# A change to a kernel

A Trainium2 kernel in raw Bass. Each change is traced through the code before it is run; then its result is given, and at the end why.

## The inputs

From the reference program:

~~~python
D_MODEL = 2048
BATCH = 1
SEQ = 256
DEPTH = 2
EPS = 1e-6
M_WIDTH = D_MODEL // 4
M_HEAD_DIM = 128
M_HEADS = M_WIDTH // M_HEAD_DIM
M_CHUNK = 128
M_CONV = 4
S_WIDTH = D_MODEL // 4
S_GROUP = 16
S_GROUPS = S_WIDTH // S_GROUP
S_STATE = 64
S_DT_MIN = 0.001
S_DT_MAX = 0.1
N_WIDTH = D_MODEL - M_WIDTH - S_WIDTH
N_HEAD_DIM = 128
N_HEADS = N_WIDTH // N_HEAD_DIM
N_KV_HEADS = N_HEADS // 4
CMP_BLOCK = 32
CMP_STRIDE = 16
CMP_HIDDEN = N_HEAD_DIM
SLC_BLOCK = 64
SLC_TOPK = 16
WINDOW = 512
Q_BLOCK = 128
ROPE_THETA = 10000.0
NEG_INF = -1e30
FORCED_SCORE = 1e9
D_FF = ((8 * D_MODEL // 3 + 127) // 128) * 128
FFN_CONV = 3
PROJ_SIZES = (2 * M_WIDTH, M_WIDTH, M_WIDTH, M_HEADS, M_HEADS, S_WIDTH, N_WIDTH, 6 * N_KV_HEADS * N_HEAD_DIM, 3 * N_HEADS)
D_PROJ = 4 * M_WIDTH + 2 * M_HEADS + S_WIDTH + N_WIDTH + 6 * N_KV_HEADS * N_HEAD_DIM + 3 * N_HEADS
kernel_name = "hybrid_mlstm_s5_nsa_trunk"
~~~

The reference program's inputs, by name, type and shape:

~~~text
x: float32 [1, 256, 2048]
c: float32 [1, 2048]
positions: int32 [1, 256]
w_ada: float32 [2, 2048, 12288]
b_ada: float32 [2, 12288]
g_pre_mix: float32 [2, 2048]
g_post_mix: float32 [2, 2048]
g_pre_ffn: float32 [2, 2048]
g_post_ffn: float32 [2, 2048]
w_in: float32 [2, 2048, 5152]
w_out: float32 [2, 2048, 2048]
m_conv_w: float32 [2, 4, 1024]
m_conv_b: float32 [2, 1024]
m_i_bias: float32 [2, 4]
m_f_bias: float32 [2, 4]
m_norm_g: float32 [2, 4, 128]
s_lam_re: float32 [2, 32, 64]
s_lam_im: float32 [2, 32, 64]
s_log_dt: float32 [2, 32]
s_b_re: float32 [2, 32, 64, 16]
s_b_im: float32 [2, 32, 64, 16]
s_c_re: float32 [2, 32, 16, 64]
s_c_im: float32 [2, 32, 16, 64]
s_d: float32 [2, 512]
s_w_glu: float32 [2, 512, 512]
s_b_glu: float32 [2, 512]
n_cmp_pos: float32 [2, 2, 32, 128]
n_cmp_w1: float32 [2, 2, 4096, 128]
n_cmp_w2: float32 [2, 2, 128, 128]
f_w_up: float32 [2, 2048, 11008]
f_conv_w: float32 [2, 3, 5504]
f_conv_b: float32 [2, 5504]
f_w_down: float32 [2, 5504, 2048]
~~~

## The kernel

This version passes the check below. Parts that the changes do not touch are left out, as marked.

~~~python
import numpy as np
import concourse.bass as bass
from concourse import mybir
from concourse.alu_op_type import AluOpType as ALU
from contextlib import ExitStack
F32 = mybir.dt.float32
F32R = mybir.dt.float32r
I32 = mybir.dt.int32
ACT = mybir.ActivationFunctionType
AX = mybir.AxisListType
P = 128
D, SEQ, DEPTH = 2048, 256, 2
EPS = 1e-6
KT = D // P
TT = SEQ // P
# ... lines 16 to 45 left out
SPLIT = 4
AHEAD = SPLIT
XN_PARTS = 4
HEAD_UNITS, HEAD_SLOTS = 4, 6
HT, HW = 12, 4
HG = HT // HW
# ... lines 52 to 76 left out
ORDER = (*range(T_U, T_Q), *range(T_KV, T_QK), GATES, *range(T_Q, T_KV), *range(T_QK, NPROJ), *range(T_U))
NT = len(ORDER)
N_KV, N_G, N_Q, N_QK, N_V = (ORDER.index(t) for t in (T_KV, GATES, T_Q, T_QK, T_V))
K_OUT = (*range(8, KT), *range(4, 8), *range(4))
R_CMP, R_IN, R_OUT, R_GLU = 0, N_CMP, N_CMP + 4, N_CMP + 10
NRAW = R_GLU + 2
CMP_TILE, IN_TILE, OUT_TILE, GLU_TILE, MB_TILE = 10, 18, 22, 32, 35
CMP_AT = ([HT + 2 + i // 2 for i in range(N_CMP)], [CMP_TILE + i for i in range(N_CMP)])
def _ring_places(l):
    tile = CMP_AT[l] + [IN_TILE + i for i in range(4)] + [OUT_TILE + i for i in range(6)] + [GLU_TILE + i for i in range(2)]
    split, raw, at = [], [], 0
    for c in range(S_OUT):
        split.append(at)
        at += 1
        for n in range(NRAW):
            if min(2 * tile[n] + 4, S_OUT - 1) == c:
                raw.append(at)
                at += 1
    return split, raw, -(-at // RING) * RING
RING_SPLIT, RING_RAW = ([_ring_places(l)[i] for l in range(DEPTH)] for i in range(2))
RING_OUT = _ring_places(0)[2]
RING_USED = sorted(RING_SPLIT[0] + RING_RAW[0])
assert RING_USED == sorted(RING_SPLIT[1] + RING_RAW[1])
RING_IN = [sum(1 for q in RING_USED if q % RING == s) for s in range(RING)]
RING_LAYER = [n + CYCLES for n in RING_IN]
def ring_place(l, c):
    return RING_SPLIT[l][c] if c < S_OUT else RING_OUT + c - S_OUT
def ring_count(l, at):
    s = at % RING
    n = sum(1 for q in RING_USED if q % RING == s and q <= at) if at < RING_OUT else RING_IN[s] + (at - RING_OUT) // RING + 1
    return (l * RING_LAYER[s] + n) * 16
UC = 1
UNITS = 6 * D // UC
UCH = KT
AW = 1024
AU = 6 * D // AW
UG = AW // P
ACH = AW * D // (P * AW)
ASLOT = 4
U_IN, N_IN = (4, 20), (4, 0)
# ... lines 117 to 127 stand in the diff
                  ("log_dt", ST), ("f_conv_w", 3 * FT), ("f_conv_b", FT), ("i_bias", 1), ("f_bias", 1),
                  ("cmp_pos", 2 * CB), ("s_b_re", ST * SC), ("s_b_im", ST * SC), ("s_c_re", ST * SC),
                  ("s_c_im", ST * SC), ("s_d", UT), ("cmp_w2", 2 * P)):
    A_OFF[_name] = (_o, _w)
    _o += _w
A_W = _o
GAINS = 4 * KT
K_OFF, _o = {}, 0
for _name, _w in (("ident", P), ("ones", P), ("inv_freq", 1), ("half_pi", 1), ("quarter", 1), ("eps", 1), ("magic", 1),
                  ("rot", P), ("mask", 2 * P), ("mask_t", P), ("cmp_mask", TT * NC), ("cmp_valid", TT * NC),
                  ("sel", MH * P), ("steps", SEQ)):
    K_OFF[_name] = (_o, _w)
    _o += _w
K_W = _o
K_FIRST = K_OFF["rot"][0]
def trunk(nc, x, c_cols, pos, consts, aux_d, ada_d, ada_b, glu_d, stream, out):
    with ExitStack() as ctx:
        def sb(name, shape, dt=F32):
            return ctx.enter_context(nc.sbuf_tensor(name, shape, dt))
        xs = sb("xs", [P, TT, D])
        at_xs = nc.sbuf_base - TT * D * 4
        side = nc.alloc_sbuf_tensor_at("side", [P, TT * D], F32, offset=at_xs, align_bytes=32)
        scratch = sb("scratch", [P, 2 * KT * SEQ])
        at = nc.sbuf_base - 2 * KT * SEQ * 4
        hT = nc.alloc_sbuf_tensor_at("hT", [P, KT, 2, SEQ], F32R, offset=at, align_bytes=32)
        hT_hi, hT_lo = hT[:, :, 0, :], hT[:, :, 1, :]
        mix = sb("mix", [P, NMIX, SEQ])
        ring = sb("ring", [P, RING, CH])
        w_hi = sb("w_hi", [P, SPLIT, CH], F32R)
        at_hi = nc.sbuf_base - SPLIT * CH * 4
        ada_hi = nc.alloc_sbuf_tensor_at("ada_hi", [P, SPLIT * CH], F32, offset=at_hi, align_bytes=32)
        w_lo = sb("w_lo", [P, SPLIT, CH], F32R)
        at_lo = nc.sbuf_base - SPLIT * CH * 4
        ada_lo = nc.alloc_sbuf_tensor_at("ada_lo", [P, SPLIT * CH], F32, offset=at_lo, align_bytes=32)
        x_hi = sb("x_hi", [P, 2, SEQ], F32R)
# ... lines 163 to 168 left out
        ada_w = sb("ada_w", [P, ASLOT, AW])
# ... lines 170 to 184 left out
        stat = sb("stat", [P, 8])
# ... lines 186 to 191 left out
        gates_t = sb("gates_t", [P, TT, 3 * NH])
        gt_d = nc.dram_tensor("gate_rows", (DEPTH, 2, D), F32).ap()
        x_d = nc.dram_tensor("x_kept", (P, TT, D), F32).ap()
# ... lines 195 to 205 left out
        class Signal:
            def __init__(self, name, per_layer=None):
                self.sem = ctx.enter_context(nc.semaphore(name))
# ... lines 209 to 214 left out
            def wait(self, eng, l, k):
                eng.wait_ge(self.sem, l * self.per_layer + k)
# ... lines 217 to 224 left out
        ada_full = [sem(f"ada_full{s}") for s in range(ASLOT)]
        out_done = [sem(f"out_done{t}") for t in range(TT)]
        w_used = sem("w_used")
        x_kept, x_back = sem("x_kept"), sem("x_back")
        x_root = sem("x_root")
# ... lines 230 to 243 left out
        rstd = Signal("rstd", 8)
# ... lines 245 to 257 left out
        in_ev = Signal("in_ev", NT)
# ... lines 259 to 277 left out
        ITEMS = [(g, qt, kind) for g in range(NKV) for qt in range(TT) for kind in range(3)]
# ... lines 279 to 281 left out
        ns_y = Signal("ns_y", NKV * TT)
# ... lines 283 to 311 left out
        xn = mix[:, 0:KT, :].rearrange("p a b -> p (a b)").rearrange("p (t d) -> p t d", t=TT)
        o_gated = mix[:, KT:2 * KT, :].rearrange("p a b -> p (a b)").rearrange("p (t d) -> p t d", t=TT)
# ... lines 314 to 330 left out
        def head_tile(l, n):
            return (n // 2, n % 2 * SEQ) if l == 0 and n < HT else (n % 2, 0)
# ... lines 333 to 379 left out
        def _(sp):
# ... lines 381 to 383 left out
            def load(l, at, src):
# ... lines 385 to 388 left out
                elif before:
                    q = before[-1]
                    if q in RING_RAW[l]:
                        raw_used.wait(sp, l, RING_RAW[l].index(q) + 1)
                    elif l == 0 and RING_SPLIT[l].index(q) < 2 * HT - HG:
                        sp.wait_ge(head_used, RING_SPLIT[l].index(q) + 1)
                    elif l == 0 and RING_SPLIT[l].index(q) < 2 * HT:
                        sp.wait_ge(w_used, 2 * HW * (RING_SPLIT[l].index(q) % HG + 1))
                    else:
                        sp.wait_ge(raw_free, l * NS + RING_SPLIT[l].index(q) + 1)
# ... lines 399 to 403 left out
                if l == 0 and at in RING_SPLIT[l][0:2 * HT]:
# ... lines 405 to 424 left out
            for l in range(DEPTH):
                for c in range(S_OUT):
                    t = ORDER[c // 2]
                    load(l, RING_SPLIT[l][c], head_src(c) if l == 0 and c < 2 * HT else
                         stream[l * CHUNKS + (C_GATES if t == GATES else (t - T_U) % NPROJ * 2) + c % 2, :, :])
                    if l and c == RING - 1:
                        for t in range(TT):
# ... lines 432 to 450 left out
            for t in range(TT):
                x_ready.wait(sp, DEPTH - 1, 3 + t)
                sp.dma_start(out[0, t * P:(t + 1) * P, :], xs[:, t, :]).then_inc(out_done[t], 16)
            for t in range(TT):
                sp.wait_ge(out_done[t], 16)
        @block.gpsimd
        def _(pool):
            def wait(sem_, value):
                value = value if isinstance(value, int) else pool.to_reg(value)
                pool.wait_ge(c_in, 16)
                pool.wait_ge(sem_, value)
            def unit(u):
                if not isinstance(u, int):
                    u = nc.s_assert_within(u, 0, DEPTH * AU - 1)
                for j in range(ACH):
                    s = j % ASLOT
                    wait(ada_step, ACH * u + (j - ASLOT + 1))
# ... lines 468 to 481 left out
            for l in range(DEPTH):
                rc = rope_c[:, :].unsqueeze(1).to_broadcast([P, 2, SEQ])
                rs = rope_s[:, :].unsqueeze(1).to_broadcast([P, 2, SEQ])
                def rope(n):
                    t = ROPE_TILES[n]
                    x2 = mix[:, t:t + 2, :]
                    in_ev.wait(pool, l, ORDER.index(t + 1) + 1)
                    pool.tensor_tensor(rp_buf(n), rp_buf(n), rs, ALU.mult)
                    rp_t.by(pool.tensor_tensor(x2, x2, rc, ALU.mult))
                    rp_t.wait(pool, l, n + 1)
                    rp_d.by(pool.tensor_tensor(x2, x2, rp_buf(n), ALU.add))
                def blocks(kv):
                    if kv:
                        in_ev.wait(pool, l, N_KV + 4)
                    else:
                        rp_d.wait(pool, l, 1)
                    pool.memset(blk_all[:, kv, :, 2 * NC:CW], 0.0)
                    for h in range(NKV):
                        x3 = mix[:, (T_KC, T_VC)[kv] + h, :].rearrange("p (n s) -> p s n", s=CS)
                        for hf in range(2):
                            o = A_OFF["cmp_pos"][0] + kv * CB + hf * CS
                            e = aux[:, o:o + CS].unsqueeze(2).to_broadcast([P, CS, NC])
                            b = pool.tensor_tensor(blk[:, kv, hf * CS:(hf + 1) * CS, h, :], x3[:, :, hf:hf + NC], e,
                                                   ALU.add)
                    blk_ready.by(b)
                def ada_issue(j):
                    u = U_IN[l] + j // ACH
                    wait(ada_step, ACH * U_IN[l] + j - ASLOT + 1)
                    pool.dma_start(ada_w[:, j % ASLOT, :], ada_src(u * UG + j % ACH // 2, j % 2)).then_inc(ada_full[j % ASLOT], 16)
                issued = [0]
                def ada_until(m):
                    for j in range(issued[0], min(m, N_IN[l] * ACH)):
                        ada_issue(j)
                        issued[0] = j + 1
                ada_until(ASLOT)
                for k in range(NT):
                    if k == N_KV + 1:
                        rope(0)
                        ada_until(2 * ASLOT)
                        blocks(0)
# ... lines 522 to 528 stand in the diff
                for a in range(N_OUT[l]):
                    unit(U_OUT[l] + a)
                for i in range(N_UP[l]):
                    unit(U_UP[l] + i)
                for a in range(N_DOWN[l]):
                    unit(U_DOWN[l] + a)
                if l < DEPTH - 1:
                    wait(w_used, l * NS + S_DOWN + 1)
                    pool.dma_start(aux[:, :], aux_d[l + 1, :, :]).then_inc(aux_in, 16)
        @block.tensor
        def _(pe):
            def raw_full(l, n):
                pe.wait_ge(ring_full[RING_RAW[l][n] % RING], ring_count(l, RING_RAW[l][n]))
            def split_ready(n):
                pe.wait_ge(raw_free, n + 1)
            def norm_transposes(l, n):
                for t in range(TT):
                    for b in range(8):
                        if b % (8 // XN_PARTS) == 0:
                            xn_ready.wait(pe, l, (2 * n + t) * XN_PARTS + b * XN_PARTS // 8 + 1)
                        for k in range(2):
                            m = pe.transpose(ps[:, b, k * SEQ + t * P:k * SEQ + (t + 1) * P],
                                             xn[:, t, (2 * b + k) * P:(2 * b + k + 1) * P], ident)
                        if t == TT - 1:
                            h_tr.by(m)
            def first_proj(l):
                for b in range(8):
                    for n in range(2):
                        half = b // 4
                        if b % 4 == 0:
                            split_ready(l * NS + 2 * n + half)
                        h_lo.wait(pe, l, min(b + 1 + n, 8))
                        for k in (2 * b, 2 * b + 1):
                            ks = slice(k % KH * P, (k % KH + 1) * P)
                            for p, (w, h) in enumerate(((w_hi, hT_hi), (w_hi, hT_lo), (w_lo, hT_hi))):
                                m = pe.matmul(ps[:, n, 0:SEQ], w[:, 2 * n + half, ks], h[:, k, :],
# ... lines 565 to 579 left out
            def to_tokens(n, x0, c, k, summed=None):
                xs_ = (k + 1) % 2
                pe.wait_ge(xlo_ready, x0 + 1)
                for half in (range(2) if summed is None else (1, 0)):
# ... lines 584 to 587 left out
                    for t in range(TT):
# ... lines 589 to 597 left out
            def last_to_tokens(l, n, x0, c, k):
                for t in range(TT):
# ... lines 600 to 626 left out
            def head_products(k):
                h_hi.wait(pe, 0, k + 1)
                for j in range(HT):
# ... lines 630 to 641 left out
            for l in range(DEPTH):
# ... lines 643 to 652 left out
                def s5_in_weights(ut):
# ... lines 654 to 657 left out
                    else:
                        s5_tr_ev.wait(pe, l, ut)
                        if l == 0:
                            s5_own_ev.wait(pe, l, sum(k < HEAD_IN[ut] for k in HEAD_OWN))
# ... lines 662 to 666 left out
                def s5_own_weights(ut):
                    s5_pow.wait(pe, l, ut + 1)
                    if ut:
                        s5_own_ev.wait(pe, l, ut)
                    own_bank = 6 if l == 0 and ut < len(HEAD_OWN) else 4
                    if own_bank == 6:
                        s5_tr_ev.wait(pe, l, sum(k < HEAD_OWN[ut] for k in HEAD_IN))
                    elif l == 0:
                        in_ev.wait(pe, l, HT)
                    for q in range(SQ):
                        o = ps[0:SC, own_bank, q * P:(q + 1) * P]
                        j = SQ * ut + q
                        for part, name in ((0, "s_b_re"), (1, "s_b_im")):
                            pe.matmul(o, A(name, SC * j, SC * j + SC),
                                      pw_c[:, part, q, 0:SL, :].rearrange("p k c -> p (k c)"), start=part == 0, stop=False)
                        qs = slice(SC * q, SC * q + SC)
                        m = pe.matmul(ps[0:SC, own_bank, q * P:q * P + SC], ident[:, qs], s5_skip(ut)[:, qs],
                                      start=False, stop=True)
                    s5_own.by(m)
# ... lines 686 to 783 left out
                def gate_columns():
                    in_ev.wait(pe, l, N_G + 1)
                    for t in range(TT):
# ... lines 787 to 827 left out
                        s5_g.wait(pe, l, 1)
                    elif kind == 0:
                        ns_y.wait(pe, l, n // 3)
                    if kind == 0:
                        m = pe.matmul(ps[:, 6, :], vct[:, g, :], pt[0:NC, 0, :], start=True, stop=False)
                    else:
                        for s in range(qt + 1):
                            m = pe.matmul(ps[:, 6, :], vtok[:, kind - 1, g, s, :], pt[:, s, :], start=False,
                                          stop=kind == 2 and s == qt)
                    ns_o.by(m)
                if l == 0:
                    pe.wait_ge(xt_ready, 8)
                    s5_b_transposes()
                    for k in range(KT):
                        head_products(k)
                        if k in HEAD_IN:
                            s5_in_weights(HEAD_IN.index(k))
                        if k in HEAD_OWN:
                            s5_own_weights(HEAD_OWN.index(k))
                for n in range(0 if l else HT, NT):
                    if l == 0 and n < HT + 2:
                        in_ev.wait(pe, l, 2 * (n - HT) + 2)
                        h_lo.wait(pe, l, 8)
                    elif n >= 2:
                        if N_QK <= n - 2 < N_V:
                            qk_cv.wait(pe, l, n - 2 - N_QK + 1)
                        else:
                            in_ev.wait(pe, l, n - 1)
                    if n == 0:
                        first_proj(l)
                    elif n >= 2:
                        proj(l, 2 * n, n % 2)
                    if l and n == 1:
                        s5_b_transposes()
                    if l and n - 2 in S5_B:
# ... lines 863 to 870 stand in the diff
                    for i in range(N_CMP):
                        if n == CMP_AT[l][i]:
                            compress(i)
                    if n == N_G + 2:
                        gate_columns()
                    if IN_TILE <= n < IN_TILE + 4:
                        s5_in(*divmod(n - IN_TILE, 2))
                    if n == CMP_TILE + N_CMP + 2:
                        compressed()
                    if OUT_TILE <= n < OUT_TILE + 6:
                        s5_out(*divmod(n - OUT_TILE, 3))
                    if n == ITEM_TILE - 2:
                        v_tokens(0)
                    if n == ITEM_TILE:
                        v_tokens(1)
                    if 0 <= n - ITEM_TILE < NI:
                        scores(n - ITEM_TILE)
                    if 0 <= n - ITEM_TILE - 1 < NI:
                        weights_t(n - ITEM_TILE - 1)
                    if 0 <= n - ITEM_TILE - 2 < NI:
                        weighted_sum(n - ITEM_TILE - 2)
                    if GLU_TILE <= n < GLU_TILE + 2:
                        glu(n - GLU_TILE)
                    if n == MB_TILE:
                        glu_z.wait(pe, l, 4)
                        mg_d.wait(pe, l, 2)
                        for ck in range(2):
                            pe.transpose(ps[:, 7, 4 * ck:4 * ck + 4], rows(3, ck * P, (ck + 1) * P), K("ident", 0, 4, 4))
                        m_row.wait(pe, l, 1)
                        for ck in range(2):
                            m = pe.transpose(ps[:, 7, 8 + 4 * ck:12 + 4 * ck], rows(0, ck * P, (ck + 1) * P), K("ident", 0, 4, 4))
                        mb_mm.by(m)
                    if n == NT - 2:
                        select(2, 6, 0)
                    if n == NT - 1:
# ... lines 906 to 909 left out
                    if n == NT - 3:
                        m_tokens(0)
                    if n == NT - 2:
                        m_tokens(1)
                def piece(j):
# ... lines 915 to 918 left out
                    for t in range(TT):
# ... lines 920 to 926 left out
                def last_pieces():
                    for t in range(TT):
# ... lines 929 to 966 left out
                in_ev.wait(pe, l, NT)
# ... lines 968 to 1054 left out
        def _(s):
# ... lines 1056 to 1065 left out
            s.sem_inc(hi_ready, 2 * HT)
# ... lines 1067 to 1070 left out
            for l in range(DEPTH):
                def w_head(c, i=0, used=True, l=l):
                    at = ring_place(l, c)
                    s.wait_ge(ring_full[at % RING], i * (BODY // RING * 16) + ring_count(l, at))
                    if used:
                        s.wait_ge(w_used, l * NS + i * BODY + (c - SPLIT + 1))
                    s.activation(w_hi[:, c % SPLIT, :], ring[:, at % RING, :], ACT.Copy).then_inc(hi_ready, 1)
                def x_head(k, t, used=None, flip=0):
                    src = mtile(t)
                    if used is not None:
                        apart(w_used, used)
# ... lines 1082 to 1090 left out
                def rms(n, t, l=l):
# ... lines 1092 to 1102 left out
                    if n % 2:
# ... lines 1104 to 1111 left out
                        rms_act.by(s.activation(junk[:, far], src[:, far], ACT.Square, accum_out=stat[:, t:t + 1]))
                    else:
                        rms_act.by(s.activation(junk, src, ACT.Square, accum_out=stat[:, t:t + 1]))
                    rms_act.wait(s, l, 2 * n + t + 1)
                    rstd.by(s.activation(stat[:, 2 + t:3 + t], stat[:, t:t + 1], ACT.Sqrt, bias=bias, scale=1.0 / D))
# ... lines 1117 to 1124 left out
                def joint(n, l, c):
                    rms(2 * n + 1, 0)
                    if c is not None:
                        w_head(c, l=l)
                        w_head(c + 1, l=l)
                    rms(2 * n + 1, 1)
                    if c is not None:
                        rms((2 * n + 2) % 4, 0, l)
                        w_head(c + 2, l=l)
                        w_head(c + 3, l=l)
                        rms((2 * n + 2) % 4, 1, l)
                def h_evac(n, heads):
                    modA_ready.wait(s, l, n + 1)
                    for b in range(8):
                        if b in heads:
                            w_head(heads[b], used=False)
# ... lines 1141 to 1156 left out
                def head_scaled(t):
                    s.wait_ge(x_root, t + 1)
                    for i in range(XN_PARTS):
                        part = slice(i * D // XN_PARTS, (i + 1) * D // XN_PARTS)
                        xn_ready.by(s.activation(xn[:, t, part], xs[:, t, part], ACT.Identity, scale=stat[:, 4 + t:5 + t]))
# ... lines 1162 to 1176 left out
                def in_tile(n):
                    s.wait_ge(w_used, l * NS + 2 * (n | 1 if l == 0 and n < HT else n) + 2)
# ... lines 1179 to 1191 left out
                    else:
# ... lines 1193 to 1195 left out
                        if n2 is not None:
                            to = rp_buf(n2)[:, t - ROPE_TILES[n2], :]
                            if t == T_KV and l:
                                s.wait_ge(x_kept, l * TT * 16)
# ... lines 1200 to 1224 left out
                def s5_angles():
                    s5_pd.wait(s, l, 1)
                    s5_pa.by(s.activation(SP5(2), SP5(1), ACT.Exp))
                    s5_pd.wait(s, l, 3)
                    s5_pa.by(s.activation(SP5(7), SP5(5), ACT.Sin))
                    s5_pa.by(s.activation(SP5(8), SP5(6), ACT.Sin))
# ... lines 1231 to 1243 left out
                def out_weights(ut):
                    s5_pow.wait(s, l, ut + 1)
                    if ut:
                        s.wait_ge(st_out, l * (2 * UT * 16) + ut * 32)
                    to = slice(ut % 2 * 512, ut % 2 * 512 + 512)
                    for part in range(2):
                        s.dma_start(d_out[l, part, ut // 2, :, to].rearrange("p (j x) -> p j x", j=SQ),
                                    pw_c[:, part, :, 1:SL + 1, :].rearrange("p j k c -> p j (k c)")).then_inc(st_out, 16)
                def own_weights(ut):
                    own_bank = 6 if l == 0 and ut < len(HEAD_OWN) else 4
                    s5_own.wait(s, l, ut + 1)
                    s5_zero.wait(s, l, 1)
                    if ut:
                        s.wait_ge(st_own, l * (UT * 16) + ut * 16)
                    src = ps[0:SC, own_bank, :].rearrange("p (j x) -> p j x", j=SQ)
                    for k in range(SL):
                        n = (k + 1) * SC
                        m = s.activation(pw_own[SC * k:SC * (k + 1), :, P - n:P], src[:, :, 0:n], ACT.Copy)
                    s5_own_ev.by(m)
                    s5_own_ev.wait(s, l, ut + 1)
                    s.dma_start(d_own[l, ut // 2, :, ut % 2 * 512:ut % 2 * 512 + 512], pw_own.rearrange("p j x -> p (j x)")
                                ).then_inc(st_own, 16)
# ... lines 1266 to 1280 left out
                    ns_e.by(e)
                def weights_out(n):
                    g, qt, kind = ITEMS[n]
                    ns_t.wait(s, l, n + 1)
                    if n:
                        ns_o.wait(s, l, n)
                    if kind == 0:
                        ns_pt.by(s.activation(pt[0:NC, 0, :], ps[0:NC, 4, :], ACT.Copy))
                    else:
                        ns_pt.by(s.activation(pt[:, 0:qt + 1, :], ps[:, 4:4 + qt + 1, :], ACT.Copy))
                def heads_out(n):
                    g, qt, kind = ITEMS[n]
                    ns_o.wait(s, l, n + 1)
                    ns_y.by(s.activation(mix[:, T_Q + GQ * g:T_Q + GQ * (g + 1), qt * P:(qt + 1) * P],
                                         ps[:, 6, :].rearrange("p (h t) -> p h t", h=GQ), ACT.Copy))
                def glu_gate(a):
                    raw_used.wait(s, l, R_GLU + a + 1)
                    for n in range(2):
                        o = A_OFF["s_b_glu"][0] + 2 * a + n
                        glu_z.by(s.activation(glu_z_t[:, 2 * a + n, :], ps[:, 7, n * SEQ:(n + 1) * SEQ],
                                              ACT.Sigmoid, bias=aux[:, o:o + 1]))
                def compress_part(i):
                    raw_used.wait(s, l, R_CMP + 4 * i + 4)
                    if i:
                        ch_s.wait(s, l, 1)
                    ch_p.by(s.activation(cmp_part, ps[:, 5, 0:P], ACT.Copy))
                def compress_gelu(i):
                    ch_s.wait(s, l, i + 1)
                    ch_g.by(s.activation(hid[:, i, :], ps[:, 6, 0:2 * NC], ACT.Gelu_apprx_tanh))
                if l == 0:
                    s5_steps()
                    s.wait_ge(x_in, 16)
                    for t in range(TT):
                        rms(0, t)
                    for t in range(TT):
# ... lines 1316 to 1328 stand in the diff
                        if k - 1 in HEAD_OWN:
# ... lines 1330 to 1341 stand in the diff
                            s.wait_ge(sm, (l + 1) * count * 16)
                    w_head(2 * n + AHEAD)
                    in_tile(n)
                    w_head(2 * n + AHEAD + 1)
                    if l:
                        if n == 0:
                            s5_steps()
                        if n == 1:
                            s5_b_columns()
                        if n == 2:
                            s5_angles()
                        if 3 <= n < 7:
                            s5_tokens(n - 3)
                        if n == 7:
                            s5_skips()
                        if n - 2 in S5_B:
                            in_weights(S5_B.index(n - 2))
                        if n - 3 in S5_B:
                            out_weights(S5_B.index(n - 3))
                            own_weights(S5_B.index(n - 3))
# ... lines 1362 to 1371 stand in the diff
                    for i in range(2):
                        if n == CMP_AT[l][4 * i + 3]:
                            compress_part(i)
                        if n == CMP_AT[l][4 * i + 3] + 1:
                            compress_gelu(i)
                    if n == N_G + 2:
                        sg_mm.wait(s, l, 1)
                        sg_ev.by(s.activation(gates_t[:, :, :], ps[:, 7, 0:64].rearrange("p (t n) -> p t n", t=2)[:, :, 0:24],
                                              ACT.Copy))
                    if n == CMP_TILE + N_CMP + 2:
                        cc_mm.wait(s, l, 1)
                        cc_ev.by(s.activation(kcT, ps[:, 4, 0:30], ACT.Copy))
                        cc_ev.by(s.activation(vct[:, :, :].rearrange("p h e -> p (h e)"), ps[0:NC, 4, 256:512], ACT.Copy))
                    if n in (OUT_TILE + 2, OUT_TILE + 5):
                        s5_gelu((n - OUT_TILE) // 3)
                    if n in (ITEM_TILE - 2, ITEM_TILE):
                        a = (n - ITEM_TILE + 2) // 2
                        vt_mm.wait(s, l, a + 1)
                        s5_h.wait(s, l, 2)
                        vt_ev.by(s.activation(vtok[:, a, :, :, :].rearrange("p h s e -> p (h s e)"), ps[:, 4, :], ACT.Copy))
                    if 0 <= n - ITEM_TILE - 1 < NI:
                        weights_out(n - ITEM_TILE - 1)
                    if 0 <= n - ITEM_TILE < NI:
                        exps(n - ITEM_TILE)
                    if n - ITEM_TILE - 2 in (2, 5, 8, 11):
                        heads_out(n - ITEM_TILE - 2)
                    if n == ITEM_TILE + 1:
                        gate_ev.wait(s, l, 2)
                        act.chain(s, l, s.activation(rows(2), rows(1), ACT.Abs))
                        act.chain(s, l, s.activation(rows(2), rows(2), ACT.Exp, scale=-1.0))
                        mg_a.by(s.activation(rows(2), rows(2), ACT.Ln, bias=1.0))
                    if n == ITEM_TILE + 4:
                        mg_d.wait(s, l, 2)
                        m_row.by(s.activation(rows(0), rows(5), ACT.Exp, scale=-1.0))
                        m_row.by(s.activation(rows(2, P), rows(4, P), ACT.Exp, scale=-1.0, bias=rcol[:, 0:1]))
# ... lines 1407 to 1420 left out
                    if n in (NT - 3, NT - 2):
                        ck = n - NT + 3
                        vt_mm.wait(s, l, 3 + ck)
                        vt_ev.by(s.activation(vm[:, ck, :, :].rearrange("p h e -> p (h e)"), ps[:, 7, :], ACT.Copy))
                def piece(j):
                    if j + AHEAD < 2 * KT:
                        w_head(S_OUT + j + AHEAD)
# ... lines 1428 to 1450 left out
                in_ev.wait(s, l, NT)
# ... lines 1452 to 1483 left out
                def up(i, k, first=False, last=False):
                    c = S_UP + 4 * k + AHEAD
                    w_head(c, i)
                    if not first:
                        gelu(i, k - 1)
                    w_head(c + 1, i)
                    side(i, k, 0)
                    w_head(c + 2, i)
# ... lines 1492 to 1495 left out
                    w_head(c + 3, i)
# ... lines 1497 to 1508 left out
                def down(i, k, last=False):
                    c = S_DOWN + 2 * k + AHEAD
                    w_head(c, i)
                    if last:
                        x_head(k, i * 10 + (k + 2), l * NS + i * BODY + (S_DOWN + 2 * k + 2), 1)
                    w_head(c + 1, i)
# ... lines 1515 to 1523 left out
        def _(v):
# ... lines 1525 to 1556 left out
            v.sem_inc(raw_free, 2 * HT)
# ... lines 1558 to 1562 left out
            def ada_chunk(u, j):
                v.wait_ge(ada_full[j % ASLOT], (u - HEAD_UNITS) * (ACH // ASLOT * 16) + (16 * (j // ASLOT) + 16))
                w = ada_w[:, j % ASLOT, :]
# ... lines 1566 to 1568 left out
            def ada_finish(u, col):
                v.wait_ge(ada_step, u * ACH + ACH)
# ... lines 1571 to 1580 left out
            for l in range(DEPTH):
                step = lambda ins: dve.chain(v, l, ins)
                def scaled(n, t, l=l):
                    rstd.wait(v, l, 4 * n + t + 1)
                    dve.by(v.reciprocal(stat[:, 4 + t:5 + t], stat[:, 2 + t:3 + t]))
                    v.wait_ge(dve.sem, dve.given)
                    for i in range(XN_PARTS):
                        part = slice(i * D // XN_PARTS, (i + 1) * D // XN_PARTS)
                        xn_ready.by(ts(xn[:, t, part], xs[:, t, part], stat[:, 4 + t:5 + t], None, ALU.mult, ALU.bypass))
# ... lines 1590 to 1624 left out
                def residual(n, t):
# ... lines 1626 to 1639 left out
                    rstd.wait(v, l, 4 * n + 2 + t + 1)
                    step(v.reciprocal(stat[:, 6 + t:7 + t], stat[:, 2 + t:3 + t]))
                    x_ready.by(stt(xs[:, t, :], o_gated[:, t, :], stat[:, 6 + t:7 + t], xs[:, t, :], ALU.mult, ALU.add))
# ... lines 1643 to 1662 left out
                def s5_first():
# ... lines 1664 to 1671 left out
                    step(v.reciprocal(SP5(11), SP5(11)))
# ... lines 1673 to 1745 left out
                def s5_weights_b(ut):
                    if ut:
                        s5_tr.wait(v, l, ut)
                    else:
                        if l:
                            v.wait_ge(x_kept, l * TT * 16)
                        else:
                            xn_ready.wait(v, l, TT * XN_PARTS)
# ... lines 1754 to 1826 left out
                    if kind == 0:
                        s3 = ps[:, 2, 0:64].rearrange("p (h s) -> p h s", h=GQ)[:, :, 0:NC]
                        m3 = K("cmp_mask", qt * NC, (qt + 1) * NC)
                    else:
                        s3 = ps[:, 2:4, :].rearrange("p a (c s) -> p (a c) s", c=2)[:, :, 0:nk]
                        m3 = K("mask", (1 - qt) * P, 2 * P)
                    step(stt(p3, s3, SCALE, m3.unsqueeze(1).to_broadcast([P, GQ, nk]), ALU.mult, ALU.add))
                    ns_m.by(v.tensor_reduce(att_s[:, n % 2, 0:4], p3, AX.X, ALU.max, negate=True))
                def weighted(n):
                    g, qt, kind = ITEMS[n]
                    nk = NC if kind == 0 else (qt + 1) * P
                    p3 = pr[:, n % 2, :, 0:nk]
                    st3 = att_s[:, n % 2, :]
                    ns_e.wait(v, l, n + 1)
                    if n == 0:
                        sg_ev.wait(v, l, 1)
                    step(v.reciprocal(st3[:, 8:12], st3[:, 4:8]))
                    step(tt(st3[:, 8:12], st3[:, 8:12],
                            gates_t[:, qt, :].rearrange("p (h c) -> p h c", c=3)[:, GQ * g:GQ * (g + 1), kind], ALU.mult))
                    w3 = st3[:, 8:12].unsqueeze(2).to_broadcast([P, GQ, nk])
                    if kind == 0:
                        step(tt(p3, p3, w3, ALU.mult))
                        ok = K("cmp_valid", qt * NC, (qt + 1) * NC).unsqueeze(1).to_broadcast([P, GQ, nk])
                        ns_p.by(tt(p3, p3, ok, ALU.mult))
                    else:
                        ns_p.by(tt(p3, p3, w3, ALU.mult))
                def m_decay(ck):
                    m_sel.wait(v, l, ck + 1)
                    if ck == 0:
                        mb_ev.wait(v, l, 1)
                        glu_y.wait(v, l, 1)
                    for h in range(MH):
                        hs = slice(h * P, (h + 1) * P)
                        d = stt(m_dt[ck][:, hs], ps[:, 2, hs], bcol[:, ck, h:h + 1], K("mask_t"), ALU.add, ALU.add)
                    m_dlog.by(d)
# ... lines 1862 to 1871 stand in the diff
                            s5_second()
                        if n == 8:
                            s5_powers()
                        if n == 9:
                            s5_scaled()
                        if n >= 8 and n % 4 == 0:
                            head_rest(n // 4 - 2)
                        if n in HEAD_B:
                            s5_weights_b(HEAD_B.index(n))
                        if n in HEAD_C:
                            s5_weights_c(HEAD_C.index(n))
                    head_rest(6)
                    head_rest(7)
                    h_tmp.given += 8 - len(H_BY_ACT)
                    v.sem_inc(h_tmp.sem, 8 - len(H_BY_ACT))
                for k in range(0 if l else HT - 2, NT):
                    w_rest(2 * k + AHEAD)
                    if N_QK <= k < N_V:
                        qk_conv(k)
                    w_rest(2 * k + AHEAD + 1)
                    if k == GLU_TILE + 2:
                        glu_z.wait(v, l, 4)
                        glu_y.by(tt(mix[:, T_U:T_U + 4, :], mix[:, T_U:T_U + 4, :], glu_z_t, ALU.mult))
                    if 0 <= k - ITEM_TILE < NI:
                        masked(k - ITEM_TILE)
                    for j in range(ada_share(N_IN[l], k - 1), ada_share(N_IN[l], k)):
                        u = U_IN[l] + j // ACH
                        ada_chunk(u, j % ACH)
                        if j % ACH == ACH - 1:
                            ada_finish(u, mod_col(u))
                    if l:
                        if k == 1:
                            s5_first()
                        if k == 3:
                            s5_second()
# ... lines 1907 to 1910 left out
                        if k in S5_B:
                            s5_weights_b(S5_B.index(k))
                        if k - 1 in S5_B:
                            s5_weights_c(S5_B.index(k - 1))
                    elif k in LATE_C:
                        s5_weights_c(len(HEAD_OWN) + LATE_C.index(k))
                    if k == (S5_B[0] + 2 if l else HT):
                        s5_phases()
                    if k == (S5_B[1] + 2 if l else HT + 2):
# ... lines 1920 to 1926 left out
                    if k == NT - 2:
# ... lines 1928 to 1935 left out
                def m_inverse(ck, den):
# ... lines 1937 to 1940 left out
                    m_inv.by(v.reciprocal(m_r[ck], m_q[ck]))
                def m_normed(ck, num):
                    m_rs.wait(v, l, ck + 1)
                    m_inv.wait(v, l, ck + 1)
                    step(v.reciprocal(m_f[ck], m_q[ck]))
# ... lines 1946 to 1957 left out
                def out_ada(n):
                    for j in range(ada_done[0], min(ada_done[0] + n, N_OUT[l] * ACH)):
                        u = U_OUT[l] + j // ACH
                        ada_chunk(u, j % ACH)
                        if j % ACH == ACH - 1:
                            ada_finish(u, mod_col(u))
                    ada_done[0] = min(ada_done[0] + n, N_OUT[l] * ACH)
                def piece(j):
                    if j + AHEAD < 2 * KT:
                        w_rest(S_OUT + j + AHEAD)
# ... lines 1968 to 2001 left out
                for j in range(6, 2 * KT - 2):
# ... lines 2003 to 2006 left out
                    out_ada(1 if j + AHEAD < 2 * KT else 2)
# ... lines 2008 to 2035 left out
                def up(i, k, first=False, ada=None, to=modf, at=0, last=False):
                    c = S_UP + 4 * k + AHEAD
# ... lines 2038 to 2069 left out
                    up(8, k, last=k == 2)
                gated(8, 2)
                v.wait_ge(ff_mul, (l + 1) * (FREE + FT))
                x_rest(1, 1, l * NXS + 2 * KT + 1, 1)
                gate_gain(1, "g_post_ffn")
                def down(i, k, last=False):
                    c = S_DOWN + 2 * k + AHEAD
                    w_rest(c, i)
                    if last:
                        x_rest(k, i * 10 + (k + 2), l * NXS + i * 10 + (2 * KT + k + 2), 1)
                    w_rest(c + 1, i)
                    if not last:
                        x_rest(k, i * 10 + (k + 2), l * NXS + i * 10 + (2 * KT + k + 2), 1)
                for i in range(4):
                    for k in range(10):
                        down(i, k)
                        for j in range(ACH * N_DOWN[l] * (10 * i + k) // 40, ACH * N_DOWN[l] * (10 * i + k + 1) // 40):
                            u = U_DOWN[l] + j // ACH
                            ada_chunk(u, j % ACH)
                            if j % ACH == ACH - 1:
                                ada_finish(u, mod_col(u))
                down(4, 0, True)
                if l < DEPTH - 1:
                    joint(1, l + 1, 0, "g_pre_mix")
                else:
                    for t in range(TT):
                        residual(1, t)
        wrong = [(str(sg.sem), sg.given, sg.per_layer) for sg in every if sg.given != DEPTH * sg.per_layer]
        assert not wrong, wrong
ROPE_TILES = [T_KC, T_KS, T_KW, T_Q, T_Q + 2, T_Q + 4, T_Q + 6]
ROPE_STEPS = (8, 12)
DVE_STEPS, ACT_STEPS = 210, 8
H_BY_ACT = (2, 5, 7)
ROPE_OF = {t + h: n for n, t in enumerate(ROPE_TILES) for h in range(2)}
ROPE_AT = [ORDER.index(t + 1) + 1 for t in ROPE_TILES[1:]]
# ... lines 2105 to 2111 stand in the diff
    return a.reshape(a.shape[0], n, P).transpose(0, 2, 1)
def _weights(i):
    out = np.empty((DEPTH, CHUNKS, P, CH), np.float32)
    def columns(w, c0, n):
        w = w[:, :, c0:c0 + n * P].reshape(DEPTH, 2, KH, P, n, P)
        return w.transpose(0, 4, 1, 3, 2, 5).reshape(DEPTH, 2 * n, P, CH)
    def rows(w, n):
        return w.reshape(DEPTH, n, P, 2, CH).transpose(0, 1, 3, 2, 4).reshape(DEPTH, 2 * n, P, CH)
    w_in = i["w_in"]
    at = 0
    for c0, n in ((2056, 4), (2568, 8), (3592, 12), (0, 8), (1024, 4), (1536, 4)):
        out[:, at:at + 2 * n] = columns(w_in, c0, n)
        at += 2 * n
    gates = np.zeros((DEPTH, D, P), np.float32)
    for row, c0, n in ((G_I, 2048, MH), (G_F, 2052, MH), (G_N, 5128, 3 * NH)):
        gates[:, :, row:row + n] = w_in[:, :, c0:c0 + n]
    out[:, C_GATES:C_CMP] = columns(gates, 0, 1)
    out[:, C_CMP:C_OUT] = i["n_cmp_w1"].reshape(DEPTH, 8, 8, P, P).transpose(0, 1, 3, 2, 4).reshape(DEPTH, 8, P, CH)
    out[:, C_OUT:C_UP] = rows(i["w_out"], KT)
    up = out[:, C_UP:C_DOWN].reshape(DEPTH, FT, 2, 2, P, CH)
    for branch in range(2):
        up[:, :, branch] = columns(i["f_w_up"], branch * DFF, FT).reshape(DEPTH, FT, 2, P, CH)
    out[:, C_DOWN:] = rows(i["f_w_down"], FT)
    return out.reshape(DEPTH * CHUNKS, P, CH)
def _params(i):
    out = np.zeros((DEPTH, P, A_W), np.float32)
    def put(name, a):
        o, w = A_OFF[name]
        out[:, :a.shape[1], o:o + w] = a.reshape(DEPTH, a.shape[1], w)
    for n in ("g_pre_mix", "g_post_mix", "g_pre_ffn", "g_post_ffn"):
        put(n, _columns(i[n], KT))
    put("m_conv_w", i["m_conv_w"].reshape(DEPTH, 4, 8, P).transpose(0, 3, 2, 1))
    put("m_conv_b", _columns(i["m_conv_b"], 8))
    put("m_norm_g", i["m_norm_g"].transpose(0, 2, 1))
    put("s_d", _columns(i["s_d"], 4))
# ... lines 2147 to 2165 left out
def _constants():
# ... lines 2167 to 2179 left out
    t = r[:, None, None] + P * np.arange(TT)[None, :, None]
# ... lines 2181 to 2214 left out
~~~

## The check

Each version is built for the chip and then run in the instruction-level simulator with its race detector on. The run must end, and the outputs must be finite and agree with the reference within bounds. A version can fail by a data race, a semaphore race, a deadlock, NaN or inf, wrong values, a read of memory that it has not written, or a refusal by the build. The simulator fills memory that was never written with NaN and refuses most reads of bytes that still belong to an earlier tile. The race detector takes semaphore waits and drains, with what follows from them, as order. Queue order serves between TensorE's matmuls and transposes, except in the row-tile case below; on another engine it does not order a compute instruction's write after an earlier compute instruction's read, whatever the distance. It also counts as data races, when nothing orders them, two engines on one PSUM bank and 32-partition quadrant, reads included; two matmuls from different row tiles of one tiling mode into one bank and quadrant; and two Pool instructions in which different Q7 cores both read or both write the same 16 partitions, the cores being counted from each operand's start partition. A wait on an engine's compute instruction covers its earlier compute instructions. Most reads of SBUF or PSUM bytes last written under another tensor's name are refused, padding included.

## Change 1, to the kernel above

~~~diff
--- before.py
+++ after.py
@@ -117,11 +117,12 @@
 U_OUT, N_OUT = (8, 20), (2, 2)
 U_UP, N_UP = (10, 22), (8, 2)
 U_DOWN, N_DOWN = (18, None), (2, 0)
-ADA_EARLY, ADA_RATE = 18, 4
+ADA_FIRST = [0] * (HT - 1) + [3, 6, 9, 10, 11, 12, 13]
 def ada_share(n, k):
-    early = ADA_RATE * min(max(k - HT + 2, 0), ADA_EARLY - HT)
-    left = n * ACH - ADA_RATE * (ADA_EARLY - HT)
-    return (early + left * min(max(k + 2 - ADA_EARLY, 0), NT + 1 - ADA_EARLY) // (NT + 1 - ADA_EARLY)) if n else 0
+    if not n or k < len(ADA_FIRST):
+        return ADA_FIRST[max(k, 0)] if n else 0
+    e = len(ADA_FIRST)
+    return ADA_FIRST[-1] + (n * ACH - ADA_FIRST[-1]) * (k + 1 - e) // (NT - e)
 A_OFF, _o = {}, 0
 for _name, _w in (("g_pre_mix", KT), ("g_post_mix", KT), ("g_pre_ffn", KT), ("g_post_ffn", KT), ("m_conv_w", 32),
                   ("m_conv_b", 8), ("m_norm_g", 4), ("s_b_glu", 4), ("lam_re", ST), ("lam_im", ST),
@@ -522,7 +523,6 @@
                         ada_until(3 * ASLOT)
                     if k == N_KV + 3:
                         blocks(1)
-                        ada_until(4 * ASLOT)
                     if k in ROPE_AT:
                         rope(ROPE_AT.index(k) + 1)
                     ada_until(ada_share(N_IN[l], k) + ASLOT if k >= HT - 2 else 0)
@@ -863,8 +863,8 @@
                         s5_in_weights(S5_B.index(n - 2))
                     if l and n - 3 in S5_B:
                         s5_own_weights(S5_B.index(n - 3))
-                    if l == 0 and n - 2 in LATE_C:
-                        s5_own_weights(len(HEAD_OWN) + LATE_C.index(n - 2))
+                    if l == 0 and n - 3 in LATE_C:
+                        s5_own_weights(len(HEAD_OWN) + LATE_C.index(n - 3))
                     for i in range(N_CMP):
                         if n == CMP_AT[l][i] + 1 and i % 4 == 3:
                             compress_sum(i // 4)
@@ -1316,13 +1316,14 @@
                         head_scaled(t)
                     for b in range(8):
                         head_turned(b)
-                    s5_angles()
                     modA_ready.wait(s, l, 1)
                     for k in range(KT):
                         head_h(k)
                         if k == 0:
                             s5_b_columns()
                         if k == 1:
+                            s5_angles()
+                        if k == 2:
                             s5_skips()
                         if k - HEAD_LAG in HEAD_IN:
                             in_weights(HEAD_IN.index(k - HEAD_LAG))
@@ -1330,12 +1331,14 @@
                             out_weights(HEAD_OWN.index(k - 1))
                         if k - HEAD_LAG in HEAD_OWN:
                             own_weights(HEAD_OWN.index(k - HEAD_LAG))
-                    for c in range(2 * HT, 2 * HT + AHEAD):
+                    for c in range(2 * HT, 2 * HT + 2):
                         w_head(c, used=False)
                     for n in range(HT):
                         if n == HF:
                             h_lo.wait(s, l, 8)
                         in_tile(n)
+                        if n in (5, 8):
+                            w_head(2 * HT + 2 + n // 8, used=False)
                 for n in range(0 if l else HT, NT):
                     if n == N_QK:
                         for sm, count in ((st_in, UT), (st_out, 2 * UT), (st_own, UT)):
@@ -1362,10 +1365,10 @@
                     else:
                         if n < HT + 4:
                             s5_tokens(n - HT)
-                        if n - 1 in LATE_C:
-                            out_weights(len(HEAD_OWN) + LATE_C.index(n - 1))
                         if n - 2 in LATE_C:
-                            own_weights(len(HEAD_OWN) + LATE_C.index(n - 2))
+                            out_weights(len(HEAD_OWN) + LATE_C.index(n - 2))
+                        if n - 3 in LATE_C:
+                            own_weights(len(HEAD_OWN) + LATE_C.index(n - 3))
                     if n == (S5_B[1] + 3 if l else HT + 4):
                         tables(0)
                         tables(1)
@@ -1862,10 +1865,9 @@
                 if l == 0:
                     for n in range(HEAD_UNITS * UG):
                         head_chunk(n)
-                        if n == 2:
-                            for t in range(TT):
-                                rstd.wait(v, l, t + 1)
-                                v.reciprocal(stat[:, 4 + t:5 + t], stat[:, 2 + t:3 + t]).then_inc(x_root, 1)
+                        if n < TT:
+                            rstd.wait(v, l, n + 1)
+                            v.reciprocal(stat[:, 4 + n:5 + n], stat[:, 2 + n:3 + n]).then_inc(x_root, 1)
                         if n == 4:
                             s5_first()
                         if n == 7:
@@ -2105,7 +2107,7 @@
 S5_B = (6, 9, 12, 15)
 HEAD_B, HEAD_C = (10, 16, 21, 26), (13, 23)
 HEAD_IN, HEAD_OWN, HEAD_LAG = (4, 7, 9, 12), (6, 11), 2
-LATE_C = (HT, HT + 3)
+LATE_C = (HT - 2, HT + 2)
 ITEM_TILE = 27
 GT_SLOT = 33
 def _columns(a, n):
~~~

### Trace

1. Hunks, in order.
   - `ada_share`: new table `ADA_FIRST` (18 entries) for `ada_w` chunks; touches `ada_full`, `ada_step`.
   - Pool: `ada_until(4 * ASLOT)` after `blocks(1)` goes.
   - PE: late `s5_own_weights` at `n - 3 in LATE_C`; PSUM bank 4, `s5_own`.
   - ACT head: `s5_angles` moves behind `modA_ready.wait` to k = 1, `s5_skips` to k = 2; `s5_pa`.
   - ACT: `w_head` 26 and 27 move between `in_tile` calls; `w_hi` slots 2 and 3, `hi_ready`.
   - ACT: `out_weights` at n-2, `own_weights` at n-3; `pw_c`, `pw_own`, `st_out`, `st_own`.
   - DVE: the reciprocals for `x_root` at n = 0 and 1; `stat`.
   - `LATE_C` becomes (10, 14).

2. `ada_share`. ACH = 1024*2048/(128*1024) = 16 and N_IN = (4, 0), so layer 0 has 64 chunks. The table gives 0 for k ≤ 10, then 3, 6, 9, 10, 11, 12, 13 for k = 11..17. At k = 18 the formula gives 13 + 51*1//(NT-18); at k = NT-1 the fraction is one, hence 64. DVE starts at k = HT-2 = 10 with share(9) = 0, so every chunk is consumed once. Layer 1 has n = 0 and returns 0, including the call with k = -1. Counts are unchanged.

3. Does each chunk arrive? Pool issues chunk j after `wait(ada_step, ACH * U_IN[l] + j - ASLOT + 1)`, so j needs j-3 of these consumed. The first `ada_until(ASLOT)` issues 0..3. DVE k = 11 takes 0..2, and k = 12 takes 3..5. Chunks 4 and 5 come from `ada_until(2 * ASLOT)`, after `rope(0)`, which waits only for early tiles. DVE k = 13 takes 6..8; chunk 8 is issued in the next `ada_until(3 * ASLOT)`, after 5 consumed. Chunks 9, 10, 11 serve k = 14, 15, 16. Chunk 12 is wanted at k = 17; the removed call used to issue it. Now the line `ada_until(ada_share(N_IN[l], k) + ASLOT ...)` issues up to 13 chunks at Pool step 13, so chunk 12 exists. Growth per step is at most 3 up to k = 17. Pool step k-1 therefore covers DVE step k there, and Pool step k covers it anyway.

4. Does Pool block something DVE needs first? `ada_until(8)` waits for 4 consumed, which now happens at DVE k = 12 (share 6). `blocks(0)` follows. The first compressions in layer 0 are at PE n = `HT + 2` = 14. DVE k = 12 needs ACT's `w_head(28)` and `w_head(29)`, which need `w_used` 25 and 26 from PE n = 12. None of that needs `blk_ready`.
   `blocks(1)` follows `ada_until(12)`, which needs 8 consumed: DVE k = 13, after `w_rest(30)` and `w_rest(31)`, which need PE n = 13. The second compression starts at n = 16. No cycle. Removing the fourth `ada_until` only lets Pool proceed sooner; its slot order is still guarded by `ada_step`.

5. `LATE_C`. DVE runs `for k in range(0 if l else HT - 2, NT)`, so k = 10 and 14 are both visited, with indices 2 and 3. PE starts at n = 12 and runs them at 13 and 17. ACT runs `out_weights` at 12 and 16, and `own_weights` at 13 and 17. All four values occur, so the Signal totals hold.

6. Order of the S5 late chain. DVE k = 10 does `w_rest(24)`, `w_rest(25)`, then `s5_weights_c(2)`. ACT has written 24 and 25 before its first `in_tile`. Unit 1's readers of `pw_c` are issued in the head: PE at `HEAD_OWN` k = 11, ACT `out_weights` at k = 12. So whatever reuse wait the left-out body holds can be met.
   PE n = 13: `s5_pow` 3 comes from DVE k = 10, `s5_own_ev` 2 from the ACT head, and `in_ev.wait(pe, l, HT)` from `in_tile(11)`. ACT n = 12 needs `s5_pow` 3; ACT n = 13 needs `s5_own` 3, sent after PE's projection of tile 13.
   DVE k = 14's call for unit 3 by itself needs at most ACT n = 12 and PE n = 13. PE n = 17 needs `s5_pow` 4 from k = 14 and `s5_own_ev` 3 from ACT n = 13. No loop.

7. Does bank 4 collide at n = 13? Head tiles 8 and 9 lie in bank `n // 2` = 4. The wait for `in_ev` 12 covers their evacuation. Projections at n = 12 onward use banks 0 and 1, and the printed `compress_part` and `compress_gelu` read 5 and 6; the copies into `kcT` and `vct` read bank 4, but at n = 20. ACT reads bank 4 after `s5_own.wait(s, l, ut + 1)`, and PE's next write waits for `s5_own_ev`. Closed for printed users. The Trainium skill's PSUM page makes the unit bank × quadrant, so a semaphore on completion is what is needed, and it is there.

8. `w_head` 26 and 27. `n in (5, 8)` gives 24+2+0 = 26 and 24+2+1 = 27, in ascending order, so `hi_ready` still counts 24, then 25..28. Each waits for its `ring_full`. Writing slots 2 and 3 later on the same queue cannot weaken a write-after-read guard that was satisfied earlier. DVE k = 11 waits for them, while ACT's tiles 0..8 need `w_used` up to 20, which the PE head sends, and `h_lo` 8, which DVE finishes before its k loop. PE n = 13 needs them and follows n = 12, which needs only 24, 25 and `in_ev` 2. PE's wait for `in_ev` 12 sits after that projection. No cycle.

9. `x_root`. DVE n = 0 runs `rstd.wait(v, l, 1)` after `head_chunk(0)`, and n = 1 waits for 2. ACT produces both in `rms(0, t)` after `s5_steps()` and `x_in`, with no printed dependence on a DVE chunk. `head_scaled(t)` waits for `t + 1`, and the increments come in that order, so the stat columns 4 and 5 are ready when read. Bodies of `s5_steps` and `rms` are partly left out.

10. `s5_angles`, the sharpest question: DVE at n = 7 runs `s5_second()`, needing `s5_pa`, while ACT now stands first at `modA_ready.wait(s, l, 1)`, `head_h(0)`, `s5_b_columns`, `head_h(1)`. Could the data for these come only after n = 7 on DVE? The bodies of `head_chunk` and `head_h` are left out. There are 32 chunks for 16 tiles, and `head_rest(n // 4 - 2)` at n = 8, 12, ... processes blocks of two tiles; that spacing fits two chunks per tile, so tiles 0 and 1 would need chunks 0..3. `head_rest(0)` at n = 8 needs ACT's first tiles, so `modA_ready` 1 must come no later than chunk 8. A signal sent only at chunk 7 is still before `s5_second`; chunk 8 is the narrow bad case, and nothing printed points to it. `s5_pd` 1 comes from `s5_first` at n = 4, by which time chunks 0..4 are done, so even a wait inside `s5_first` could be met. `s5_b_columns` depends on PE transposes that follow `xt_ready` 8, given earlier.

11. `s5_skips` at k = 2: PE's first reader is `s5_own_weights(0)` after `head_products(6)`, whose `h_hi.wait(pe, 0, 7)` is, going by the names, met by ACT's `head_h(6)`, later than the skips on ACT. A wait on that instruction covers the earlier ones.

12. Weighing. No fault is established. No new operand or allocation appears, and semaphore counts are kept. The riskiest new access is PE's bank 4 write at n = 13, closed by `in_ev.wait(pe, l, HT)`. The remaining risk is a deadlock around `s5_angles` behind `modA_ready`, resting on left-out lines. The forecast is a pass.

Verdict before the run: it passes the check (chance of passing: 80 in 100).

### Result

The version passed the check. It also gave the right result on a Trainium2 chip.

## Why change 1 passed

A near version deadlocked:

~~~text
DeadlockException: Deadlock detected!
simulate(): machine quiescent with 20 timeline(s) still parked — deadlock:
  core 0 I-11715: parked on SemWait { wait: SyncWait { sync_type: semaphore, id: 172, ant_name: Some("s5_pow"), wait_mode: sem_ge_imm, wait_value: Some(4), wait_reg: None }, receive_overhead_ns: 4 }
  core 0 I-142: parked on SemWait { wait: SyncWait { sync_type: semaphore, id: 123, ant_name: Some("raw_free"), wait_mode: sem_ge_imm, wait_value: Some(35), wait_reg: None }, receive_overhead_ns: 0 }
[cut]
~~~

From that version to this one:

~~~diff
--- before.py
+++ after.py
@@ -1366,6 +1366,6 @@
                         if n < HT + 4:
                             s5_tokens(n - HT)
-                        if n - 1 in LATE_C:
-                            out_weights(len(HEAD_OWN) + LATE_C.index(n - 1))
+                        if n - 2 in LATE_C:
+                            out_weights(len(HEAD_OWN) + LATE_C.index(n - 2))
                         if n - 3 in LATE_C:
                             own_weights(len(HEAD_OWN) + LATE_C.index(n - 3))
~~~

The easiest place to break was the first late unit on ACT. `LATE_C` now starts at `HT - 2` = 10, while ACT's layer-0 loop, `range(0 if l else HT, NT)`, starts at 12. `if n - 2 in LATE_C` emits `out_weights(2)` at n = 12, the first trip, and `out_weights(3)` at 16.

The near version kept `n - 1`. Index 10 would need n = 11, which never comes, so `out_weights(2)` is missing and `out_weights(3)` falls at n = 15. `st_out` then stops at 64, while `s.wait_ge(st_out, l * (2 * UT * 16) + ut * 32)` asks for 96 at unit 3, so a hang is certain.

The message shows an earlier stop: `s5_pow` ≥ 4, the first wait of `out_weights(3)`, likely on ACT. `raw_free` ≥ 35 would follow `w_rest(34)` at DVE k = 15, so DVE likely stopped at k = 14 in `s5_weights_c(3)`, whose body is left out, waiting for unit 2's missing read of `pw_c`.

In the kernel before the change, 12 + 1 = 13 lay inside the loop. The deciding rule is from the code: a shifted trigger must stay inside its loop's range. On the chip this version gave the right result; no chip run of the near version is shown.

The trace in hindsight. Step 5 decided it: it put `out_weights` at 12 and 16 and `own_weights` at 13 and 17, all inside ACT's range. It did not point out that 12 is the very first trip, the margin the near version lost; the last step named the bank 4 write as riskiest instead.

Step 8 says that PE n = 12 needs only 24, 25 and `in_ev` 2, but the printed line `h_lo.wait(pe, l, 8)` stands there too; the same step takes that count to be met before DVE's k loop, so its conclusion stands. Step 6 rested on left-out lines for what DVE k = 14 needs, and step 10 on a guess about which chunks `head_h` needs. Steps 8 and 9 also leaned on unseen bodies. The pass settles the doubt about `s5_angles` behind `modA_ready`: that order does not deadlock.

To carry over. When a change lowers the indices at which a unit is triggered inside engine loops, recompute every `n - d in ...` test against that engine's own loop start, and count that each unit is emitted once on each engine.
